# A change to a kernel

A Trainium2 kernel in raw Bass. Each change is traced through the code before it is run; then its result is given, and at the end why.

## The inputs

From the reference program:

~~~python
D_MODEL = 1024
BATCH = 1
SEQ = 256
DEPTH = 2
N_MIXERS = 4
Q_BLOCK = 128
GATHER_CHUNK = 16
MAX_POS_OFFSET = 4096
MLA_HEADS = 8
MLA_NOPE = 128
MLA_ROPE = 64
MLA_V = 128
MLA_Q_RANK = 256
MLA_KV_RANK = 256
ROPE_BASE = 10000.0
MOBA_HEADS = 8
MOBA_HD = 128
MOBA_BLOCK = 256
MOBA_TOPK = 3
NSA_HEADS = 8
NSA_GROUPS = 2
NSA_HD = 128
NSA_CMP_LEN = 32
NSA_CMP_STRIDE = 16
NSA_SEL_BLOCK = 64
NSA_SEL_TOPN = 16
NSA_WINDOW = 512
NSA_FORCE_BONUS = 100.0
SB_HEADS = 8
SB_HD = 128
D_FF = 2816
CONV_W = 3
LN_EPS = 1e-5
RMS_EPS = 1e-6
NEG = -1e30
TINY = 1e-30
DEEPNORM_ALPHA = (2 * DEPTH) ** 0.25
DEEPNORM_BETA = (8 * DEPTH) ** -0.25
HEAD_DIM = 64
A_Q_HEADS = 8
A_KV_HEADS = 2
A_GROUP = A_Q_HEADS // A_KV_HEADS
WINDOW = 128
BLOCK = 128
B_HEADS = 8
A_WIDTH = A_Q_HEADS * HEAD_DIM
A_KV_WIDTH = A_KV_HEADS * HEAD_DIM
B_WIDTH = B_HEADS * HEAD_DIM
ATTN_WIDTH = A_WIDTH + B_WIDTH
ATTN_IN = sum(ATTN_SPLITS)
REL_BUCKETS = 32
REL_MAX_EXACT = 16
REL_MAX_DIST = 128
LRU_BLOCKS = 8
def setup_inputs(seed=0):
    out = dict(first_inputs(seed))
    for name, value in second_inputs(seed + 1).items():
        if name != "x":
            out[name + "_2"] = value
    return out
def setup_inputs(seed=0):
    import zlib
    import numpy as np
    out = dict(_drawn_inputs(seed))
    spreads = {}
    factors = {'ffn_conv_b': 8.0,
     'mla_q_norm': 8.0,
     'mla_kv_norm': 8.0,
     'rel_bias_2': 8.0,
     'norm_g_2': 7.186,
     'ada_b_2': 3.603,
     'attn_sinks_2': 64.0,
     'attn_b_f_2': 4.105,
     'lru_conv_b_2': 6.17,
     'lru_w_a_2': 3.219,
     'lru_b_a_2': 64.0,
     'lru_b_x_2': 33.728}
    for name, (base, spread) in spreads.items():
        noise = np.random.default_rng([zlib.crc32(name.encode()), seed]).standard_normal(out[name].shape)
        drawn = base * np.exp(spread * noise) if base else spread * noise
        out[name] = __import__('jax').numpy.asarray(drawn.astype(out[name].dtype))
    for name, factor in factors.items():
        out[name] = (out[name] * factor).astype(out[name].dtype)
    return out
~~~

## The kernel

This version passes the check below. Parts that the changes do not touch are left out, as marked.

~~~python
from contextlib import ExitStack
import numpy as np
import concourse.bass as bass
from concourse import mybir
P = 128
D = 1024
KT = D // P
S = 256
QB = S // P
DFF = 2816
FT = DFF // P
FI = FT // 2
HEADS = 8
NOPE, ROPE, VD = 128, 64, 128
MLA_RANK = 256
# ... lines 16 to 21 left out
CAUSAL = P + S
# ... lines 23 to 29 left out
ACT = mybir.ActivationFunctionType
AX = mybir.AxisListType
F32 = mybir.dt.float32
F32R = mybir.dt.float32r
I32 = mybir.dt.int32
RAW = 3
UNITS = 6
# ... lines 37 to 43 stand in the diff
VZ = 10
C_ID, C_SWAP32, C_SWAP64, C_DUP, C_DUPS = (i * P for i in range(5))
C_MASK = 5 * P
C_COL = C_MASK + CAUSAL
C_SELF, C_SEL1 = C_COL + 6, C_COL + 14
C_BUCKET = C_COL + 22
C_END = C_BUCKET + 2 * S
PB = [
    [("c", 8), ("c_2", 8), ("q_norm", 2), ("kv_norm", 2), ("norm_g", 16), ("final_g", 8), ("conv2_w", 32),
     ("conv2_b", 8), ("b_a", 8), ("b_x", 8), ("lam", 8)],
# ... lines 54 to 89 left out
def weight_stream(w):
    out = []
    def cols(key, src, n0, n=256, copies=1):
        out.append((key, [(src[:, n0:n0 + n].rearrange("(k p) c -> p k c", p=P), i * n) for i in range(copies)],
                    n * copies))
    def rows2(name, src):
        for m in range(4):
            out.append(((name, m), [(src[m * 256:(m + 1) * 256, :].rearrange("(k p) c -> p k c", p=P), 0)], D))
    def ffn(i):
        for it in range(FI + 1):
            if it < FI:
                cols(("ffa", i, it), w["ffn_w_in"][i], it * 256)
                cols(("ffb", i, it), w["ffn_w_in"][i], DFF + it * 256)
            if it:
                src = w["ffn_w_out"][i][(it - 1) * 256:it * 256, :]
                out.append((("ffo", i, it - 1), [(src.rearrange("(k p) c -> p k c", p=P), 0)], 1024))
    mla_in = w["mla_w_in"][0]
    cols(("mla_in", 0), mla_in, 0)
    cols(("mla_in", 1), mla_in, 256)
    cols(("mla_in", 2), mla_in, 512, 64)
    for j in range(2):
        for name, width in (("uq", 768), ("ukv", 1024)):
            src = w[f"mla_w_{name}"][0][:, j * width:(j + 1) * width]
            if name == "uq":
                src = src.rearrange("(k p) (h c) -> p k h c", p=P, h=4)
                out.append(((name, j), [(src[:, k:k + 1, :, a:b], at) for k in range(2)
                                        for a, b, at in ((0, NOPE, 0), (NOPE, NOPE + ROPE, 4 * NOPE))], width))
            else:
                out.append(((name, j), [(src.rearrange("(k p) c -> p k c", p=P), 0)], width))
    rows2("mla_o", w["mla_w_o"][0])
    ffn(0)
    for part in range(3):
        for m in range(4):
            cols(("moba_in", part * 4 + m), w["moba_w_in"][0], part * 1024 + m * 256)
# ... lines 124 to 126 left out
    cols(("a_kv", 0), ain, 512)
    cols(("f", 0), ain, 2304, 8, 2)
    for m in range(2):
        cols(("a_q", m), ain, m * 256)
    for m in range(2):
        cols(("b_q", m), ain, 768 + m * 256)
    for m in range(2):
        cols(("b_k", m), ain, 1280 + m * 256)
    for m in range(2):
        cols(("b_v", m), ain, 1792 + m * 256)
    for m in range(4):
        cols(("a_gate", m), ain, 2312 + m * 256)
    rows2("attn_o", w["attn_w_out_2"][0])
# ... lines 140 to 151 stand in the diff
    mod, ada = w["mod_w"], w["ada_w_2"]
    out = []
    def rows(g, parts):
        for k in range(KT):
            out.append((g, k, [(src[k * P:(k + 1) * P, a:b], at) for src, a, b, at in parts]))
    groups = [
        [(mod[0], 0, 2048, 0)], [(mod[0], 2048, 4096, 0)], [(mod[0], 4096, 5120, 0)], [(mod[0], 5120, 6144, 0)],
# ... lines 159 to 164 left out
    for g in range(len(groups)):
        rows(g, groups[g])
    return out
def build(nc, w, consts, out):
    chunks = weight_stream(w)
    chunk_of = {key: n for n, (key, _, _) in enumerate(chunks)}
    row_tiles = [2 if key[0] in ("uq", "ukv", "ffo", "mla_o", "moba_o", "attn_o", "lru_o") else KT
                 for key, _, _ in chunks]
    length = [k * width for k, (_, _, width) in zip(row_tiles, chunks)]
    mods = modulation_stream(w)
    NG = 1 + max(g for g, _, _ in mods)
    NU = 2 * len(chunks)
    def unit0(*key):
# ... lines 178 to 184 stand in the diff
    mod_landed, count = [], [0] * MODRAW
    for n, (_, _, parts) in enumerate(mods):
        if n in early:
            mod_landed.append(16)
        else:
            count[mod_slot[n]] += 16 * len(parts)
            mod_landed.append(count[mod_slot[n]])
    with ExitStack() as ctx:
# ... lines 193 to 195 left out
        def sem(name):
            if name not in sems:
                sems[name] = ctx.enter_context(nc.semaphore(name))
            return sems[name]
        raw = sb("raw", [P, RAW, 2 * UL])
# ... lines 201 to 203 left out
        h_hi = sb("h_hi", [P, KT * S], F32R)
        h_lo = sb("h_lo", [P, KT * S], F32R)
        o_hi = sb("o_hi", [P, KT * S], F32R)
        o_lo = sb("o_lo", [P, KT * S], F32R)
# ... lines 208 to 210 left out
        qz = sb("qz", [P, KT * S])
        kk = sb("kk", [P, 12 * S])
        vv = sb("vv", [P, 2 * 12 * P])
        of = sb("of", [P, KT * S])
        bias = sb("bias", [P, 8 * S])
        prob = sb("prob", [P, SD * CAUSAL])
        probT = sb("probT", [P, 2 * CAUSAL])
        cst = sb("cst", [P, C_BUCKET])
        cols = sb("cols", [P, 5 * P])
        modc = sb("modc", [P, NG * 16])
        lncol = sb("lncol", [P, 12 * KT])
# ... lines 222 to 231 left out
        bank = [ctx.enter_context(nc.psum_tensor(f"bank{i}", [P, 512], F32)) for i in range(8)]
        def tiles(t, a, b):
            return t[:, a * S:b * S]
# ... lines 235 to 242 left out
        def vtile(t, n, a=0, b=P):
            return vv[:, (t * 12 + n) * P + a:(t * 12 + n) * P + b]
        prow = kk[:, 0:5 * P]
        cos, sin, pos, angle = (tiles(bias, i, i + 1) for i in (0, 1, 6, 7))
        dist = bias[:, 2 * S:2 * S + CAUSAL]
        turns = bias[:, 4 * S:5 * S]
        pos_i = vv[:, 2048:2048 + S].bitcast(I32)
        alibi = [vv[:, (t * 12 + 8) * P:(t * 12 + 8) * P + CAUSAL] for t in range(2)]
# ... lines 251 to 257 left out
        modacc = [of[:, :] if g in (3, 5, 7) else kk[:, 8 * S:12 * S] if g == 2 else
                  vv[:, 8 * S:12 * S] if g == 10 else modsum[:, :] for g in range(NG)]
        mod_width = [max(sum(src.shape[1] for src, _ in parts) for h, _, parts in mods if h == g) for g in range(NG)]
        mod_end = [1 + max(n for n, (h, _, _) in enumerate(mods) if h == g) for g in range(NG)]
# ... lines 262 to 265 left out
        def qrows(t, h):
            return qz[:, t * D + 512 * h:t * D + 512 * h + 512]
        gain_row = [bias[:, 4 * S:8 * S], bias[:, 4 * S:8 * S], vv[:, 0:D], vv[:, 0:D]]
        offset_row = [vv[:, 0:D], kk[:, 8 * S:12 * S], vv[:, D:2 * D], vv[:, D:2 * D]]
        final_row = kk[:, 8 * S:12 * S]
        last_unit = [unit0("mla_o", 3) + 1, unit0("ffo", 0, FI - 1) + 1, unit0("moba_o", 3) + 1,
                     unit0("ffo", 1, FI - 1) + 1, unit0("attn_o", 3) + 1, unit0("lru_o", 3) + 1]
# ... lines 273 to 276 left out
        turn_index = {n: i for i, n in enumerate(sorted((0, 1, 2, 4, 5)))}
# ... lines 278 to 288 left out
        pcol = {}
        for b, rows in enumerate(PB):
            at = b * P
            for name, n in rows:
                pcol[name] = cols[:, at:at + n]
                at += n
        c_act = small[:, 0:16]
        lam8 = small[:, 16:24]
# ... lines 297 to 306 left out
        def raw_unit(u):
            n = u // 2
            half_len = length[n] // 2
            return raw[:, n % RAW, (u % 2) * half_len:(u % 2 + 1) * half_len]
        HEAD = {"mla": 0, "moba": 8, "swa": 16, "fgt": 24}
        SCALE = {"mla": (NOPE + ROPE) ** -0.5, "moba": 128 ** -0.5, "swa": HD2 ** -0.5, "fgt": HD2 ** -0.5}
        turn_keys = [("moba_in", i) for i in range(12)]
        turn_keys += [("a_kv", 0), ("f", 0)] + [(n, m) for n in ("a_q", "b_q", "b_k", "b_v") for m in range(2)]
# ... lines 315 to 320 stand in the diff
        @block.sync
        def _(sp):
            for i, name in enumerate(("c", "c_2")):
                sp.dma_start(prow[8 * i:8 * i + 8, 0:P],
                             w[name].rearrange("a (n q) -> (a n) q", q=P)).then_inc(sem("c_in"), 16)
            sp.dma_start(cst[:, C_ID:C_ID + P], consts[:, C_ID:C_ID + P]).then_inc(sem("ident_in"), 16)
            sp.dma_start(pos_i, w["positions"].broadcast_to([P, S])).then_inc(sem("pos_in"), 16)
            sp.dma_start(posq_i[:, :], w["positions"][0].rearrange("(t p) -> p t", p=P), allow_slow_non_contiguous=True).then_inc(sem("pos_in"), 16)
            sp.dma_start(cst[:, P:C_BUCKET], consts[:, P:C_BUCKET]).then_inc(sem("const_in"), 16)
            sp.dma_start(prob[0:BUCKETS + 1, 0:2 * S],
                         consts[0:BUCKETS + 1, C_BUCKET:C_END]).then_inc(sem("buckets_in"), 16)
            for n in early:
                sp.dma_start(early_slot(n), mods[n][2][0][0]).then_inc(sem(f"mod_early{n}"), 16)
            sp.dma_start(x[:, :].rearrange("p (t f) -> p t f", t=2),
                         w["x"][0].rearrange("(t p) f -> p t f", p=P)).then_inc(sem("x_in"), 16)
            sp.dma_start(sinks[:, :], w["attn_sinks_2"].broadcast_to([P, 8])).then_inc(sem("attn_in"), 16)
            for i in range(2):
                sp.dma_start(bf[8 * i:8 * i + 8, :], w["attn_b_f_2"].rearrange("a b -> b a"), allow_slow_non_contiguous=True).then_inc(
                    sem("attn_in"), 16)
            for n, (key, parts, width) in enumerate(chunks):
                if n < RAW:
                    sp.wait_ge(sem("mod_summed"), early[n] + 1)
                else:
                    sp.wait_ge(sem("w_lo_ready"), 2 * (n - RAW) + 2)
                dst = raw[:, n % RAW, 0:length[n]].rearrange("p (k c) -> p k c", c=width)
                rows = row_tiles[n] // 2
                for i, (src, at) in enumerate(parts):
# ... lines 348 to 353 stand in the diff
                                         src[:, j * rows:(j + 1) * rows]).then_inc(sem(f"w_in{n % RAW}_{j}"), 16)
            for t in range(2):
                for h in range(2):
                    sp.wait_ge(sem("out_rows"), 2 * t + h + 1)
                    sp.dma_start(out[0, t * P:(t + 1) * P, 512 * h:512 * h + 512], qrows(t, h)).then_inc(
                        sem("stored"), 16)
            sp.wait_ge(sem("stored"), 64)
        N_PARAM = sum(len(rows) for rows in PB) - 2
        @block.gpsimd
        def _(pool):
# ... lines 364 to 375 left out
            modulation(early[-1] + 1, KT)
# ... lines 377 to 379 left out
            modulation(KT, 4 * KT)
# ... lines 381 to 388 left out
            modulation(4 * KT, 7 * KT - 1)
            for h in range(2, HEADS):
                alibi_table(h)
                if h in (4, 7):
                    n = 7 * KT - 1 + (h - 4) // 3
                    modulation(n, n + 1)
            modulation(7 * KT + 1, 8 * KT)
# ... lines 396 to 399 left out
            pool.wait_ge(sem("q_rotated"), 2)
            for a in range(0, P, SKEW):
                src = bass.AP(ebias.tensor, P - 1 - a, [[CAUSAL - 1, SKEW], [SKEW * CAUSAL, 8], [1, S]])
                pool.dma_start(grid(bias[a:a + SKEW, :], 8), src).then_inc(sem("bias_in"), 16)
            modulation(8 * KT, 8 * KT + VZ)
            pool.wait_ge(sem("x_updated"), 4)
# ... lines 406 to 413 stand in the diff
        def _(pe):
            fold_n = [0]
            def start_unit(u):
                pe.wait_ge(sem("w_hi_ready"), u + 1)
                pe.wait_ge(sem("w_lo_ready"), u + 1)
            def feature_product(dst, u, cut, a_hi, a_lo, first, last):
                pe.matmul(dst, cut(hi(u)), a_hi, start=first, stop=False, skip_group_check=True)
                pe.matmul(dst, cut(hi(u)), a_lo, start=False, stop=False, skip_group_check=True)
                return pe.matmul(dst, cut(lo(u)), a_hi, start=False, stop=last, skip_group_check=True)
# ... lines 423 to 426 left out
            def columns_chunk(key, dst, a, width=256, e=None, heads=None):
                u0 = unit0(*key)
                step = min(width, P)
                for u in (u0, u0 + 1):
                    start_unit(u)
                    for k in range(4):
                        kt = 4 * (u - u0) + k
                        if e is not None:
                            pe.wait_ge(sem("h_ready"), 8 * e + kt + 1)
                        if heads is not None:
                            pe.wait_ge(sem("o_ready"), heads[kt])
                        for f in range(width // step):
                            at = k * width + f * step
                            ins = feature_product(dst[0:step, f * S:(f + 1) * S], u,
                                                  lambda r: r[:, at:at + step], tiles(a[0], kt, kt + 1),
                                                  tiles(a[1], kt, kt + 1), kt == 0 and f == 0, kt == KT - 1)
                    if u == u0:
                        ins.then_inc(sem("w_used"), 1)
                return ins
            def end_chunk(ins):
                ins.then_inc(sem("w_used"), 1)
            def turn(key):
                n = turn_of[key]
                if n >= 4:
                    pe.wait_ge(sem("turn_read"), n - 3)
                return bank[n % 4]
            def fold(g, b, parts=range(4)):
                pe.wait_ge(sem("mod_summed"), mod_end[g])
                for part in parts[:mod_width[g] // (4 * P)]:
# ... lines 456 to 458 left out
                    if part in row_parts.get(g, ()):
# ... lines 460 to 467 left out
            def norm_turns(n):
                src = x if norm_src[n] == "x" else qz
                i = turn_index[n]
                for t in range(2):
                    for m in range(KT):
# ... lines 473 to 483 left out
            def attention(kind, scores, value, pair):
                h0 = HEAD[kind]
                for t in range(HEADS + 3):
                    if t < HEADS:
# ... lines 488 to 492 left out
                        for i, (q, k) in enumerate(ops):
# ... lines 494 to 533 left out
            def out_projection(name, g=None, parts=range(4)):
                u0 = unit0(name, 0)
# ... lines 536 to 555 left out
            def ffn(l):
                for i in range(FI + 1):
# ... lines 558 to 572 left out
                    if i:
                        u0 = unit0("ffo", l, i - 1)
# ... lines 575 to 584 left out
                        else:
# ... lines 586 to 592 left out
                            row_block(unit0("ffo", l, FI - 2) + 1, (o_hi, o_lo), held, 1, 1, False, False).then_inc(sem("w_used"), 1)
                            row_block(u0, (o_hi, o_lo), slot(u0), 1, 1, False, False).then_inc(sem("w_used"), 1)
                            row_block(u0 + 1, (o_hi, o_lo), slot(u0 + 1), 1, 1, False, True).then_inc(sem("w_used"), 1)
# ... lines 596 to 640 left out
            for j in range(2):
                u0 = unit0("uq", j)
# ... lines 643 to 668 left out
                u0 = unit0("ukv", j)
# ... lines 670 to 690 left out
            attention("mla",
                      lambda h: [(tiles(qz, h, h + 1), tiles(kk, h, h + 1)),
                                 (tiles(of, h // 2, h // 2 + 1), tiles(of, 6 + h % 2, 7 + h % 2))],
# ... lines 694 to 700 left out
            for i in range(8):
                end_chunk(columns_chunk(("moba_in", i), turn(("moba_in", i)), (h_hi, h_lo), e=None if i else 2))
                if i >= 6:
                    fold(5, (5, 6), (0, 1) if i == 6 else (2, 3))
            def token_chunk(key):
                b = turn(key)
                u0 = unit0(*key)
                for u in (u0, u0 + 1):
                    start_unit(u)
                    for k in range(4):
                        kt = 4 * (u - u0) + k
                        for t in range(2):
                            at = kt * S + t * P
                            ins = token_product(b[:, t * S:(t + 1) * S], u, lambda r: r[:, k * 256:(k + 1) * 256],
                                                h_hi[:, at:at + P], h_lo[:, at:at + P], kt == 0 and t == 0,
                                                kt == KT - 1)
                    if u == u0:
                        ins.then_inc(sem("w_used"), 1)
                end_chunk(ins)
            for i in range(8, 12):
                token_chunk(("moba_in", i))
            pe.wait_ge(sem("turn_read"), 12)
            attention("moba", lambda h: [(tiles(qz, h, h + 1), tiles(kk, h, h + 1))],
# ... lines 724 to 729 left out
            key = ("a_kv", 0)
            end_chunk(columns_chunk(key, turn(key), (h_hi, h_lo), e=4))
            key = ("f", 0)
            end_chunk(columns_chunk(key, turn(key), (h_hi, h_lo), 16))
            fold(8, (5, 6))
            for name in ("a_q", "b_q"):
                for m in range(2):
                    end_chunk(columns_chunk((name, m), turn((name, m)), (h_hi, h_lo)))
            pe.wait_ge(sem("turn_read"), turn_of[("a_kv", 0)] + 1)
# ... lines 739 to 743 left out
            for m in range(2):
                end_chunk(columns_chunk(("b_k", m), turn(("b_k", m)), (h_hi, h_lo)))
            for m in range(2):
                token_chunk(("b_v", m))
            pe.wait_ge(sem("turn_read"), turn_of[("b_v", 1)] + 1)
            pe.wait_ge(sem("akv_spread"), 8)
            attention("swa",
                      lambda h: [(tiles(qz, h // 2, h // 2 + 1), tiles(kk, h // 4 * 2 + h % 2, h // 4 * 2 + h % 2 + 1))],
# ... lines 752 to 756 left out
            attention("fgt",
                      lambda h: [(tiles(qz, 4 + h // 2, 5 + h // 2), tiles(kk, 4 + h, 5 + h)),
                                 (rstd[:, S:2 * S], tiles(bias, h, h + 1))],
                      lambda h, t: vtile(t, 4 + h), True)
            pe.wait_ge(sem("shifted"), 32)
            for m in range(4):
                key = ("a_gate", m)
                end_chunk(columns_chunk(key, turn(key), (h_hi, h_lo)))
            pe.wait_ge(sem("turn_read"), turn_of[("a_gate", 1)] + 1)
            fold(9, (2, 3))
            out_projection("attn_o")
            norm_turns(5)
# ... lines 769 to 795 stand in the diff
            nxt = [0]
            def ahead(u):
                while nxt[0] <= min(u, NU - 1):
                    v = nxt[0]
                    act.wait_ge(sem(f"w_in{v // 2 % RAW}_{v % 2}"), landed[v // 2])
                    if v >= UNITS:
                        act.wait_ge(sem("w_used"), v - UNITS + 1)
                    act.activation(hi(v), raw_unit(v), ACT.Copy).then_inc(sem("w_hi_ready"), 1)
                    nxt[0] += 1
            def product(*key):
                u = unit0(*key) + 1
                ahead(u + AHEAD)
                act.wait_ge(sem("w_used"), u + 1)
            def h_high(e, m, src):
                act.activation(tiles(h_hi, m, m + 1), tiles(src, m, m + 1), ACT.Identity,
                               bias=lncol[:, 16 * e + 8 + m:16 * e + 9 + m],
                               scale=lncol[:, 16 * e + m:16 * e + m + 1]).then_inc(sem("h_hi_ready"), 1)
# ... lines 813 to 821 left out
            def squares(n, t, h, centre=False):
                if centre:
                    ins = act.activation(qrows(t, h), xrows(t, h), ACT.Square, bias=nst(t, N_PIVOT),
# ... lines 825 to 834 left out
            def root(n, t):
                act.wait_ge(stage("squared", n), 4 * order(n) + 2 * t + 2)
                act.wait_ge(stage("offset_ready", n), 2 * order(n) + t + 1)
                act.activation(nst(t, N_STD), nst(t, N_SQ + 1), ACT.Sqrt, bias=nst(t, N_OFF), scale=1.0 / D).then_inc(
                    stage("rooted", n), 1)
            def normed(n, t, h):
                act.wait_ge(stage("recip_ready", n), 2 * order(n) + t + 1)
                if norm_src[n] == "x":
                    ins = act.activation(xrows(t, h), xrows(t, h), ACT.Identity, bias=nst(t, N_NB), scale=nst(t, N_R))
                else:
                    ins = act.activation(qrows(t, h), xrows(t, h), ACT.Copy, scale=nst(t, N_R))
                ins.then_inc(sem("xn_act"), 1)
            def evict(n):
                e, i = norm_h[n], turn_index[n]
                def high(m):
                    act.wait_ge(sem("h_evicted"), 8 * i + m + 1)
                    act.activation(tiles(h_hi, m, m + 1), tiles(hf, m, m + 1), ACT.Copy).then_inc(
                        sem("h_hi_act"), 1)
                act.wait_ge(sem("coefs"), e + 1)
                for m in range(KT):
                    if m % 2 == 0:
                        act.wait_ge(sem("xn_turned"), 4 * i + m // 2 + 1)
                    act.activation(tiles(hf, m, m + 1), h_slot(m), ACT.Identity,
                                   bias=lncol[:, 16 * e + 8 + m:16 * e + 9 + m],
                                   scale=lncol[:, 16 * e + m:16 * e + m + 1]).then_inc(sem("h_evicted"), 1)
                    if m and m % 2 == 0:
                        high(m - 1)
                high(KT - 1)
# ... lines 863 to 907 left out
            def attention(kind, pair, first_unit):
# ... lines 909 to 911 left out
                for t in range(HEADS + 3):
                    if t < HEADS:
# ... lines 914 to 921 left out
                        if kind == "swa":
                            act.activation(st[:, 8:10], st[:, 2:4], ACT.Exp,
                                           bias=sinks[:, t:t + 1]).then_inc(sem("sink_ready"), 1)
                    if 1 <= t < HEADS + 1:
# ... lines 926 to 929 left out
                        act.activation(p[:, 0:P], p[:, 0:P], ACT.Copy, scale=st[:, 6:7]).then_inc(
                            sem("prob_part"), 1)
                        act.activation(p[:, P:CAUSAL], p[:, P:CAUSAL], ACT.Copy, scale=st[:, 7:8]).then_inc(
# ... lines 933 to 953 left out
            def ffn(l):
                w2, cb = pcol[f"conv_w{l}"], pcol[f"conv_b{l}"]
                for i in range(FI):
                    n = l * FI + i
                    product("ffa", l, i)
                    for t in range(2):
                        f = 2 * i + t
                        s = 2 * (n % 2) + t
                        act.activation(tiles(conv, s, s + 1), bank[0][:, t * S:(t + 1) * S], ACT.Identity,
                                       bias=cb[:, f:f + 1], scale=w2[:, 2 * FT + f:2 * FT + f + 1]).then_inc(
# ... lines 964 to 979 left out
            act.activation(c_act, bank[3][:, 0:16], ACT.Silu).then_inc(sem("c_act"), 1)
# ... lines 981 to 1006 left out
            for m in range(4):
                act.wait_ge(sem("x_turned"), 2 * m + 2)
                act.activation(tiles(qz, 2 * m, 2 * m + 2), bank[4 + m][:, :], ACT.Copy).then_inc(sem("x_copied"), 1)
            act.wait_ge(sem("bias_turned"), 1)
            act.activation(probT[0:8, 0:2 * S], bank[3][0:8, :], ACT.Copy, scale=1 / SCALE["swa"]).then_inc(
# ... lines 1012 to 1020 left out
            for j in range(2):
# ... lines 1022 to 1026 left out
                act.activation(tiles(rstd, j, j + 1), bank[3][:, j * S:(j + 1) * S], ACT.Sqrt, bias=RMS_EPS,
                               scale=1.0 / MLA_RANK).then_inc(sem("c_rooted"), 1)
# ... lines 1029 to 1034 left out
            act.activation(sin, sin, ACT.Sin, scale=const(C_COL + 1)).then_inc(sem("rotary"), 1)
            for j in range(2):
                product("uq", j)
                act.activation(tiles(qz, 4 * j, 4 * j + 2), bank[5][:, :], ACT.Copy).then_inc(sem("uq_copied"), 1)
                act.activation(tiles(qz, 4 * j + 2, 4 * j + 4), bank[6][:, :], ACT.Copy).then_inc(sem("uq_copied"), 1)
                if j:
                    act.wait_ge(sem("q_rotated"), 1)
                act.activation(tiles(of, 4, 6), bank[7][:, :], ACT.Copy).then_inc(sem("uq_copied"), 1)
# ... lines 1043 to 1048 left out
                for t in range(2):
                    at = (t * 12 + 4 * j) * P
                    act.activation(vv[:, at:at + 4 * P], bank[2 + 2 * t][:, :], ACT.Copy).then_inc(
# ... lines 1052 to 1061 left out
            def turned(key):
                product(*key)
                return bank[turn_of[key] % 4]
            for i in range(8):
                b = turned(("moba_in", i))
                dst = qz if i < 4 else kk
                act.activation(tiles(dst, 2 * (i % 4), 2 * (i % 4) + 2), b[:, :], ACT.Copy).then_inc(
                    sem("turn_read"), 1)
# ... lines 1070 to 1073 left out
            for i in range(4):
                b = turned(("moba_in", 8 + i))
                dst = vv[:, :].rearrange("p (t f) -> p t f", t=2)[:, :, 2 * i * P:(2 * i + 2) * P]
                act.activation(dst, grid(b[:, :], 2), ACT.Copy).then_inc(sem("turn_read"), 1)
            attention("moba", False, unit0("moba_o", 0))
            ln_rows(2)
            sqrt_table()
            ahead(last_unit[2] + TAIL)
# ... lines 1082 to 1086 left out
            b = turned(("a_kv", 0))
            act.activation(tiles(kk, 8, 10), b[:, :], ACT.Copy).then_inc(sem("turn_read"), 1)
            b = turned(("f", 0))
            act.wait_ge(sem("attn_in"), 16 * 3)
            act.activation(prob[0:16, 0:S], b[0:16, 0:S], ACT.Identity, bias=bf[:, :]).then_inc(sem("turn_read"), 1)
            for i, name in enumerate(("a_q", "b_q")):
                for m in range(2):
                    b = turned((name, m))
                    at = 4 * i + 2 * m
                    act.activation(tiles(qz, at, at + 2), b[:, :], ACT.Copy).then_inc(sem("turn_read"), 1)
            act.wait_ge(sem("f_abs"), 1)
            act.activation(prob[0:16, 2 * S:3 * S], prob[0:16, S:2 * S], ACT.Exp, scale=-1.0).then_inc(
# ... lines 1099 to 1101 left out
            for m in range(2):
                b = turned(("b_k", m))
                dst = grid(kk[:, (4 + 4 * m) * S:(8 + 4 * m) * S], 2)
                act.activation(dst[:, :, 0:S], grid(b[:, :], 2), ACT.Copy, scale=half[0]).then_inc(
                    sem("bk_low"), 1)
                act.activation(dst[:, :, S:2 * S], grid(b[:, :], 2), ACT.Copy, scale=half[1]).then_inc(
                    sem("turn_read"), 1)
            act.wait_ge(sem("vv_zero"), 1)
            for m in range(2):
                b = turned(("b_v", m))
                for o in range(2):
                    src = b[:, :].rearrange("p (t i o f) -> p t i o f", t=2, i=2, o=2)[:, :, :, o, :]
                    dst = vv[:, :].rearrange("p (t i o f) -> p t i o f", t=2, i=6, o=2)
                    dst = dst[:, :, 2 + 2 * m:4 + 2 * m, o, o * 64:(o + 1) * 64]
                    for t in range(2):
                        last = act.activation(dst[:, t], src[:, t], ACT.Copy)
                        last.then_inc(sem("turn_read" if o and t else "bv_part"), 1)
            attention("swa", True, unit0("a_gate", 0))
            act.wait_ge(sem("lam_abs"), 1)
            act.activation(small[:, 48:56], small[:, 40:48], ACT.Exp, scale=-1.0).then_inc(
                sem("lam_exp"), 1)
            attention("fgt", True, unit0("a_gate", 0))
            for m in range(4):
                b = turned(("a_gate", m))
                if m >= 2:
                    act.wait_ge(sem("head_gated"), m - 1)
                act.activation(prob[:, (m % 2) * 512:(m % 2 + 1) * 512], b[:, :], ACT.Silu).then_inc(
                    sem("turn_read"), 1)
                act.wait_ge(sem("head_gated"), m + 1)
                act.activation(tiles(o_hi, 2 * m, 2 * m + 2), tiles(of, 2 * m, 2 * m + 2), ACT.Copy).then_inc(
                    sem("o_hi_ready"), 1)
            sqrt_table()
            ahead(last_unit[4] + TAIL)
            rms_norm(5, 4)
            gate_bias(5)
            for m in range(4):
                b = turned(("xr", m))
                for t in range(2):
                    f = 2 * m + t
                    act.activation(tiles(kk, f, f + 1), b[:, t * S:(t + 1) * S], ACT.Identity,
                                   bias=pcol["conv2_b"][:, f:f + 1],
                                   scale=pcol["conv2_w"][:, 24 + f:25 + f]).then_inc(sem("xc_started"), 1)
                if m == 1:
                    act.wait_ge(sem("h_ready"), 48)
                    act.dma_start(final_row, w["final_g_2"].rearrange("(o f) -> o f", o=1).broadcast_to(
                        [P, D])).then_inc(sem("final_in"), 16)
# ... lines 1148 to 1185 stand in the diff
        @block.vector
        def _(dve):
            nxt, mod_n, fold_n, chain = [0], [0], [0], [0]
            def link(ins):
                chain[0] += 1
                ins.then_inc(sem("vec_step"), 1)
                dve.wait_ge(sem("vec_step"), chain[0])
            def magnitude(dst, src):
                return dve.scalar_tensor_tensor(dst, src, -1.0, src, ALU.mult, ALU.max)
            def ahead(u):
                while nxt[0] <= min(u, NU - 1):
                    v = nxt[0]
                    dve.wait_ge(sem("w_hi_ready"), v + 1)
                    dve.tensor_tensor(lo(v), raw_unit(v), hi(v).bitcast(F32), ALU.subtract).then_inc(
                        sem("w_lo_ready"), 1)
                    nxt[0] += 1
            def product(*key):
                u = unit0(*key) + 1
                ahead(u + AHEAD)
                dve.wait_ge(sem("w_used"), u + 1)
# ... lines 1206 to 1209 left out
            def modulate(count):
                for n in range(mod_n[0], mod_n[0] + count):
                    g, k, _ = mods[n]
# ... lines 1213 to 1226 left out
                mod_n[0] += count
            def fold(g, b, parts=range(4)):
                width = mod_width[g] // (4 * P)
                rows = row_parts.get(g, ())
                for part in parts[:width]:
# ... lines 1232 to 1234 left out
                    if part in rows:
# ... lines 1236 to 1243 left out
                own = [part for part in range(width) if part not in rows]
                if not own or own[-1] not in parts:
# ... lines 1246 to 1249 left out
                link(dve.tensor_tensor(modc[:, at:at + n], modc[:, at:at + n], pcol[name][:, r:r + n], ALU.add))
            def mod8(g, half):
                return modc[:, 16 * g + 8 * half:16 * g + 8 * half + 8]
            def coefficients(e, shift, scale, gain=None, offset=None):
                cs, ct = lncol[:, 16 * e:16 * e + 8], lncol[:, 16 * e + 8:16 * e + 16]
                link(dve.tensor_scalar(cs, scale, 1.0, None, ALU.add))
# ... lines 1256 to 1267 left out
            def h_low(e, m):
                dve.wait_ge(sem("h_full"), 8 * e + m + 1)
                dve.wait_ge(sem("h_hi_ready"), 8 * e + m + 1)
                dve.tensor_tensor(tiles(h_lo, m, m + 1), tiles(hf, m, m + 1),
                                  tiles(h_hi, m, m + 1).bitcast(F32), ALU.subtract).then_inc(sem("h_ready"), 1)
            def out_projection(name, after=lambda i: None):
                u0 = unit0(name, 0)
# ... lines 1275 to 1319 left out
            def low(n):
                i = turn_index[n]
                for m in range(KT):
# ... lines 1323 to 1329 left out
                    dve.tensor_tensor(tiles(h_lo, m, m + 1), tiles(hf, m, m + 1),
                                      tiles(h_hi, m, m + 1).bitcast(F32), ALU.subtract).then_inc(sem("h_ready"), 1)
# ... lines 1332 to 1555 left out
            dve.tensor_scalar(tiles(of, 7, 8), tiles(kk, 7, 8), half[1], None, ALU.mult).then_inc(
# ... lines 1557 to 1611 left out
            dve.wait_ge(sem("turn_read"), turn_of[("f", 0)] + 1)
            v = prob[0:16, 0:S]
            magnitude(prob[0:16, S:2 * S], v).then_inc(sem("f_abs"), 1)
# ... lines 1615 to 1633 left out
            product("b_k", 0)
            modulate(1)
            dve.wait_ge(sem("f_exp"), 1)
            q, r = prob[0:16, 3 * S:4 * S], of[0:16, 0:S]
            log1p(q, prob[0:16, 2 * S:3 * S], (prob[0:16, S:2 * S], r))
            product("b_k", 1)
# ... lines 1640 to 1645 left out
            for m in range(2):
                product("b_v", m)
            dve.wait_ge(sem("bias_in"), 16 * (P // SKEW))
            dve.wait_ge(sem("attn_in"), 16 * 3)
            attention("swa", True, unit0("a_gate", 0), (),
                      lambda t: (tiles(bias, t, t + 1)[:, P:S], tiles(bias, t, t + 1)))
            for h in range(HEADS):
                dve.tensor_scalar(tiles(bias, h, h + 1), rstd[:, 0:S], const(C_SELF + h), const(C_SEL1 + h),
                                  ALU.mult, ALU.add).then_inc(sem("decay_ready"), 1)
            lam, lab, lex = pcol["lam"], small[:, 40:48], small[:, 48:56]
            magnitude(lab, lam).then_inc(sem("lam_abs"), 1)
            attention("fgt", True, unit0("a_gate", 0), (2, 5), causal)
# ... lines 1658 to 1661 left out
            link(dve.tensor_scalar(lam8, small[:, 80:88], -LRU_C, None, ALU.mult))
            def o_low(src, m, count):
                dve.wait_ge(sem("o_hi_ready"), count + m + 1)
                dve.tensor_tensor(tiles(o_lo, 2 * m, 2 * m + 2), tiles(src, 2 * m, 2 * m + 2),
                                  tiles(o_hi, 2 * m, 2 * m + 2).bitcast(F32), ALU.subtract).then_inc(
                                      sem("o_ready"), 1)
            for m in range(5):
                if m < 4:
                    product("a_gate", m)
                    dve.wait_ge(sem("turn_read"), turn_of[("a_gate", m)] + 1)
                    dve.wait_ge(sem("pair_read"), 8)
                    dve.tensor_tensor(tiles(of, 2 * m, 2 * m + 2), tiles(of, 2 * m, 2 * m + 2),
                                      prob[:, (m % 2) * 512:(m % 2 + 1) * 512], ALU.mult).then_inc(
                                          sem("head_gated"), 1)
                if m:
                    o_low(of, m - 1, 16)
# ... lines 1678 to 1680 left out
            coefficients(5, mod8(9, 0), mod8(9, 1), pcol["norm_g"][:, 8:16])
# ... lines 1682 to 1688 left out
            cw = pcol["conv2_w"]
            def xc_low(m):
                dve.wait_ge(sem("xc_hi"), m + 1)
                dve.tensor_tensor(tiles(o_lo, 2 * m, 2 * m + 2), tiles(kk, 2 * m, 2 * m + 2),
                                  tiles(o_hi, 2 * m, 2 * m + 2).bitcast(F32), ALU.subtract).then_inc(
                                      sem("xc_ready"), 1)
            for m in range(4):
                product("xr", m)
                b = bank[turn_of[("xr", m)] % 4]
# ... lines 1698 to 1706 left out
                        if j:
                            link(ins)
                        else:
                            ins.then_inc(sem("xc_full"), 1)
                dve.nop().then_inc(sem("turn_read"), 1)
                if m:
# ... lines 1713 to 1753 stand in the diff
            for t in range(2):
                for h in range(2):
                    dve.scalar_tensor_tensor(qrows(t, h), xrows(t, h), nst(t, N_R), final_row[:, 512 * h:512 * h + 512],
                                             ALU.mult, ALU.mult).then_inc(sem("out_rows"), 1)
INPUTS = ["x", "c", "positions", "mod_w", "mod_b", "ln_g", "ln_b", "ffn_w_in", "ffn_conv_w", "ffn_conv_b",
          "ffn_w_out", "mla_w_in", "mla_q_norm", "mla_w_uq", "mla_kv_norm", "mla_w_ukv", "mla_w_o", "moba_w_in",
# ... lines 1760 to 1778 left out
~~~

## The check

Each version is built for the chip and then run in the instruction-level simulator with its race detector on. The run must end, and the outputs must be finite and agree with the reference within bounds. A version can fail by a data race, a semaphore race, a deadlock, NaN or inf, wrong values, a read of memory that it has not written, or a refusal by the build. The simulator fills memory that was never written with NaN and refuses most reads of bytes that still belong to an earlier tile.

## Change 1, to the kernel above

~~~diff
--- before.py
+++ after.py
@@ -37,7 +37,6 @@
 UL = 1024
 AHEAD = UNITS - 1
 MODRAW = 2
-LRU_EARLY = 1
 SD = 3
 SKEW = 8
 TAIL = 3
@@ -140,12 +139,11 @@
     lin = w["lru_w_in_2"][0]
     for m in range(4):
         cols(("xr", m), lin, m * 256)
-    for m in range(LRU_EARLY):
-        cols(("l_gate", m), lin, 1024 + m * 256)
-    for name in ("a", "x"):
-        out.append(((f"w_{name}", 0), [(w[f"lru_w_{name}_2"][0].rearrange("n w v -> w n v"), 0)], 128))
-    for m in range(LRU_EARLY, 4):
-        cols(("l_gate", m), lin, 1024 + m * 256)
+    a_and_x = [w[f"lru_w_{name}_2"][0].rearrange("n w v -> w n v") for name in ("a", "x")]
+    for i in range(2):
+        out.append((("wax", i), [(src[:, 4 * i:4 * i + 4], 0) for src in a_and_x], 128))
+        for m in ((0,), (1, 2, 3))[i]:
+            cols(("l_gate", m), lin, 1024 + m * 256)
     rows2("lru_o", w["lru_w_out_2"][0])
     return out
 def modulation_stream(w):
@@ -178,7 +176,7 @@
         return 2 * chunk_of[key]
     landed, count = [], [0] * RAW
     for n, (key, parts, _) in enumerate(chunks):
-        count[n % RAW] += 16 * (2 if key[0] == "uq" else len(parts))
+        count[n % RAW] += 16 * {"uq": 2, "wax": 1}.get(key[0], len(parts))
         landed.append(count[n % RAW])
     early = range(MODRAW, MODRAW + RAW + 1)
     mod_slot = [n % MODRAW for n in range(len(mods))]
@@ -315,6 +313,8 @@
         turn_keys += [("a_gate", m) for m in range(4)] + [("xr", m) for m in range(4)]
         turn_keys += [("l_gate", m) for m in range(4)]
         turn_of = {key: n for n, key in enumerate(turn_keys)}
+        gate_banks = [[(4, 5), (6, 7)], [(1, 2), (3, 4)]]
+        l_gate_banks = [0, 5, 6, 2]
         def early_slot(n):
             return raw[:, n - MODRAW, :] if n < MODRAW + RAW else vv[:, 0:2048]
         block = ctx.enter_context(nc.Block())
@@ -348,6 +348,8 @@
                     if key[0] == "uq":
                         to = dst[:, i // 2, at:at + 4 * src.shape[3]].rearrange("p (h c) -> p h c", h=4)
                         sp.dma_start(to, src[:, 0]).then_inc(sem(f"w_in{n % RAW}_{i // 2}"), 16)
+                    elif key[0] == "wax":
+                        sp.dma_start(dst[:, i * rows:(i + 1) * rows, :], src).then_inc(sem(f"w_in{n % RAW}_{i}"), 16)
                     else:
                         for j in range(2):
                             sp.dma_start(dst[:, j * rows:(j + 1) * rows, at:at + src.shape[2]],
@@ -406,8 +408,8 @@
             pool.memset(vv[:, :], 0.0).then_inc(sem("vv_zero"), 1)
             modulation(8 * KT + VZ, len(mods))
             for i in range(2):
-                pool.wait_ge(sem("rg_read"), 8 + 4 * i + 4)
-                pool.wait_ge(sem("xc_ready"), 4)
+                pool.wait_ge(sem("rg_read"), 8 * i + 8)
+                pool.wait_ge(sem("xc_ready"), 2 * i + 2)
                 pool.tensor_tensor(tiles(vv, 4 * i, 4 * i + 4), tiles(vv, 4 * i, 4 * i + 4),
                                    tiles(kk, 4 * i, 4 * i + 4), ALU.mult).then_inc(sem("ix_ready"), 1)
         @block.tensor
@@ -769,27 +771,30 @@
             for m in range(4):
                 key = ("xr", m)
                 end_chunk(columns_chunk(key, turn(key), (h_hi, h_lo), e=None if m else 5))
-            for m in range(LRU_EARLY):
-                key = ("l_gate", m)
-                end_chunk(columns_chunk(key, turn(key), (h_hi, h_lo)))
-            pe.wait_ge(sem("turn_read"), turn_of[("l_gate", LRU_EARLY - 1)] + 1)
-            for i, name in enumerate(("w_a", "w_x")):
-                u0 = unit0(name, 0)
-                for u in (u0, u0 + 1):
+            def gates(i):
+                for j in range(2):
+                    u = unit0("wax", i) + j
                     start_unit(u)
                     for k in range(4):
-                        n = 4 * (u - u0) + k
-                        if i == 0:
+                        n = 4 * i + k
+                        if j == 0 and k % 2 == 0:
                             pe.wait_ge(sem("xc_ready"), n // 2 + 1)
-                        ins = feature_product(bank[4 * i + n // 2][:, (n % 2) * S:(n % 2 + 1) * S], u,
+                        ins = feature_product(bank[gate_banks[i][j][k // 2]][:, (k % 2) * S:(k % 2 + 1) * S], u,
                                               lambda r: r[:, k * P:(k + 1) * P], tiles(o_hi, n, n + 1),
                                               tiles(o_lo, n, n + 1), True, True)
                     ins.then_inc(sem("w_used"), 1)
+            gates(0)
+            pe.wait_ge(sem("turn_read"), turn_of[("xr", 0)] + 1)
+            columns_chunk(("l_gate", 0), bank[l_gate_banks[0]], (h_hi, h_lo))
+            pe.wait_ge(sem("turn_read"), turn_of[("xr", 3)] + 1)
+            pe.wait_ge(sem("rg_read"), 2)
+            gates(1)
             pe.wait_ge(sem("rg_read"), 8)
-            for m in range(LRU_EARLY, 4):
-                key = ("l_gate", m)
-                end_chunk(columns_chunk(key, turn(key), (h_hi, h_lo)))
+            columns_chunk(("l_gate", 1), bank[l_gate_banks[1]], (h_hi, h_lo))
+            columns_chunk(("l_gate", 2), bank[l_gate_banks[2]], (h_hi, h_lo))
             pe.wait_ge(sem("rg_read"), 16)
+            columns_chunk(("l_gate", 3), bank[l_gate_banks[3]], (h_hi, h_lo))
+            pe.wait_ge(sem("turn_read"), turn_of[("l_gate", 2)] + 1)
             out_projection("lru_o", 10)
         @block.scalar
         def _(act):
@@ -1148,38 +1153,45 @@
                 act.wait_ge(sem("xc_full"), 2 * m + 2)
                 act.activation(tiles(o_hi, 2 * m, 2 * m + 2), tiles(kk, 2 * m, 2 * m + 2), ACT.Copy).then_inc(
                     sem("xc_hi"), 1)
-            for m in range(LRU_EARLY):
-                b = turned(("l_gate", m))
-                act.activation(prob[:, m * 512:(m + 1) * 512], b[:, :], ACT.Silu).then_inc(sem("turn_read"), 1)
-            for i, (name, dst, pb) in enumerate((("w_a", qz, "b_a"), ("w_x", vv, "b_x"))):
-                product(name, 0)
-                for n in range(KT):
-                    act.activation(tiles(dst, n, n + 1), bank[4 * i + n // 2][:, (n % 2) * S:(n % 2 + 1) * S],
-                                   ACT.Sigmoid, bias=pcol[pb][:, n:n + 1]).then_inc(sem("rg_read"), 1)
-            ahead(unit0("l_gate", LRU_EARLY) + AHEAD)
+            def decay(i):
+                a, b = 4 * i, 4 * i + 4
+                act.wait_ge(sem("rate_ready"), 4 * i + 4)
+                act.activation(tiles(bias, a, b), tiles(qz, a, b), ACT.Tanh).then_inc(sem("rate_tanh"), 1)
+                act.wait_ge(sem("rate_tanh"), i + 1)
+                act.activation(tiles(of, a, b), tiles(qz, a, b), ACT.Exp, scale=2.0).then_inc(sem("decay_exp"), 1)
+                act.wait_ge(sem("decay_exp"), 2 * i + 1)
+                act.activation(tiles(qz, a, b), tiles(qz, a, b), ACT.Exp).then_inc(sem("decay_exp"), 1)
             for i in range(2):
-                act.wait_ge(sem("rate_ready"), 4 * i + 4)
-                act.activation(tiles(bias, 4 * i, 4 * i + 4), tiles(qz, 4 * i, 4 * i + 4), ACT.Tanh).then_inc(
-                    sem("rate_tanh"), 1)
-                act.wait_ge(sem("rate_tanh"), i + 1)
-                act.activation(tiles(of, 4 * i, 4 * i + 4), tiles(qz, 4 * i, 4 * i + 4), ACT.Exp,
-                               scale=2.0).then_inc(sem("decay_exp"), 1)
-                act.wait_ge(sem("decay_exp"), 2 * i + 1)
-                act.activation(tiles(qz, 4 * i, 4 * i + 4), tiles(qz, 4 * i, 4 * i + 4), ACT.Exp).then_inc(
-                    sem("decay_exp"), 1)
-            ahead(unit0("l_gate", LRU_EARLY) + 1 + AHEAD)
+                product("wax", i)
+                for j, (dst, pb) in enumerate(((qz, "b_a"), (vv, "b_x"))):
+                    for k in range(4):
+                        n = 4 * i + k
+                        act.activation(tiles(dst, n, n + 1),
+                                       bank[gate_banks[i][j][k // 2]][:, (k % 2) * S:(k % 2 + 1) * S], ACT.Sigmoid,
+                                       bias=pcol[pb][:, n:n + 1]).then_inc(sem("rg_read"), 1)
+                ahead(unit0("l_gate", i) + AHEAD)
+                decay(i)
+                ahead(unit0("l_gate", i) + 1 + AHEAD)
             for i in range(2):
                 act.wait_ge(sem("ratio_ready"), i + 1)
                 act.activation(tiles(of, 4 * i, 4 * i + 4), tiles(of, 4 * i, 4 * i + 4), ACT.Sqrt,
                                scale=-1.0).then_inc(sem("input_root"), 1)
-            for m in range(LRU_EARLY, 4):
-                b = turned(("l_gate", m))
-                act.wait_ge(sem("ix_ready"), 2)
-                act.activation(tiles(kk, 2 * m, 2 * m + 2), b[:, :], ACT.Silu).then_inc(sem("turn_read"), 1)
-            for m in range(4):
+            def gate_out(m):
+                product("l_gate", m)
+                act.wait_ge(sem("ix_ready"), m // 2 + 1)
+                act.activation(tiles(kk, 2 * m, 2 * m + 2), bank[l_gate_banks[m]][:, :], ACT.Silu).then_inc(
+                    sem("turn_read"), 1)
+            def gated_high(m):
                 act.wait_ge(sem("l_gated"), m + 1)
                 act.activation(tiles(o_hi, 2 * m, 2 * m + 2), tiles(kk, 2 * m, 2 * m + 2), ACT.Copy).then_inc(
                     sem("o_hi_ready"), 1)
+            gate_out(0)
+            gate_out(1)
+            gate_out(2)
+            gated_high(0)
+            gate_out(3)
+            for m in range(1, 4):
+                gated_high(m)
             sqrt_table()
             ahead(last_unit[5] + TAIL)
             rms_norm(6, 5)
@@ -1713,41 +1725,38 @@
                     xc_low(m - 1)
                 modulate(1)
             xc_low(3)
-            product("l_gate", LRU_EARLY - 1)
-            product("w_a", 0)
-            for n in range(KT):
-                dve.wait_ge(sem("rg_read"), n + 1)
-                dve.tensor_scalar(tiles(qz, n, n + 1), tiles(qz, n, n + 1), lam8[:, n:n + 1], None,
-                                  ALU.mult).then_inc(sem("rate_ready"), 1)
-            product("w_x", 0)
-            ahead(unit0("l_gate", LRU_EARLY) + AHEAD)
             for i in range(2):
                 a, b = 4 * i, 4 * i + 4
+                ahead(unit0("wax", i) + 1 + AHEAD)
+                for k in range(4):
+                    n = 4 * i + k
+                    dve.wait_ge(sem("rg_read"), 8 * i + k + 1)
+                    dve.tensor_scalar(tiles(qz, n, n + 1), tiles(qz, n, n + 1), lam8[:, n:n + 1], None,
+                                      ALU.mult).then_inc(sem("rate_ready"), 1)
+                ahead(unit0("l_gate", i) + AHEAD)
                 dve.wait_ge(sem("decay_exp"), 2 * i + 2)
                 dve.scalar_tensor_tensor(tiles(of, a, b), tiles(of, a, b), 1.0, tiles(bias, a, b), ALU.add,
                                          ALU.mult).then_inc(sem("ratio_ready"), 1)
-            ahead(unit0("l_gate", LRU_EARLY) + 1 + AHEAD)
-            for i in range(2):
-                a, b = 4 * i, 4 * i + 4
-                dve.wait_ge(sem("input_root"), i + 1)
-                dve.wait_ge(sem("ix_ready"), i + 1)
-                link(dve.tensor_tensor(tiles(vv, a, b), tiles(vv, a, b), tiles(of, a, b), ALU.mult))
-                for m in range(4 * i, 4 * i + 4):
-                    dve.tensor_tensor_scan(tiles(bias, m, m + 1), tiles(qz, m, m + 1), tiles(vv, m, m + 1), 0.0,
+                ahead(unit0("l_gate", i) + 1 + AHEAD)
+            ahead(unit0("l_gate", 2) + AHEAD)
+            for m in range(4):
+                if m % 2 == 0:
+                    a, b = 2 * m, 2 * m + 4
+                    dve.wait_ge(sem("input_root"), m // 2 + 1)
+                    dve.wait_ge(sem("ix_ready"), m // 2 + 1)
+                    link(dve.tensor_tensor(tiles(vv, a, b), tiles(vv, a, b), tiles(of, a, b), ALU.mult))
+                for n in (2 * m, 2 * m + 1):
+                    dve.tensor_tensor_scan(tiles(bias, n, n + 1), tiles(qz, n, n + 1), tiles(vv, n, n + 1), 0.0,
                                            ALU.mult, ALU.add).then_inc(sem("scanned"), 1)
-            for m in range(LRU_EARLY, 4):
-                product("l_gate", m)
-            for m in range(5):
-                if m == 4:
-                    o_low(kk, 3, 20)
-                    continue
+                if m in (1, 2):
+                    ahead(unit0("l_gate", 2) + m + AHEAD)
                 dve.wait_ge(sem("turn_read"), turn_of[("l_gate", m)] + 1)
                 dve.wait_ge(sem("scanned"), 2 * m + 2)
-                dve.tensor_tensor(tiles(kk, 2 * m, 2 * m + 2),
-                                  tiles(kk, 2 * m, 2 * m + 2) if m >= LRU_EARLY else prob[:, m * 512:(m + 1) * 512],
+                dve.tensor_tensor(tiles(kk, 2 * m, 2 * m + 2), tiles(kk, 2 * m, 2 * m + 2),
                                   tiles(bias, 2 * m, 2 * m + 2), ALU.mult).then_inc(sem("l_gated"), 1)
                 if m:
                     o_low(kk, m - 1, 20)
+            o_low(kk, 3, 20)
             out_projection("lru_o", lambda i: fold(10, (0, 1)) if i == 2 else None)
             rms_norm(6, 5)
             dve.wait_ge(sem("final_in"), 16)
~~~

### Trace

1. Hunks in order.
 - Constants: `LRU_EARLY` goes.
 - `weight_stream`: order becomes xr0-3, wax0, l_gate0, wax1, l_gate1, 2, 3, lru_o. Each wax chunk holds four blocks of a and four of x.
 - `landed`: wax counts 16 per half.
 - New tables `gate_banks` and `l_gate_banks = [0, 5, 6, 2]`.
 - SP: a wax branch writes half i and increments `w_in{slot}_{i}`.
 - Pool: thresholds on `rg_read` and `xc_ready`.
 - PE: `gates(i)`, direct `columns_chunk` calls on banks 0, 5, 6, 2, and new waits.
 - ACT: `decay`, `gate_out`, `gated_high`.
 - DVE: reordered rates, scans and gating, with `ahead` in place of `product`.

2. wax load. Width 128 and `row_tiles` 8 give length 1024, halves of 512. `rows` = 4, so part 0 fills k 0-3 and part 1 fills k 4-7. The source `[:, 4 * i:4 * i + 4]` is [128, 4, 128] and the destination is the same shape. Each half semaphore gets 16 and `landed` adds 16. `raw_unit` gives unit 0 = a, unit 1 = x, and `gates` reads `r[:, k * P:(k + 1) * P]` for block n = 4i+k. The counts agree.

3. Turn numbers. moba 0-11, a_kv 12, f 13, a_q 14-15, b_q 16-17, b_k 18-19, b_v 20-21, a_gate 22-25, xr 26-29, l_gate 30-33. The xr banks are 2, 3, 0, 1. l_gate0 now goes to bank 0, whose last holder is xr2 (turn 28), yet PE waits for `turn_of[("xr", 0)] + 1` = 27. Can PE overwrite bank 0 while xr2 is being read? `gates(0)` runs first and at n=2 waits `xc_ready` >= 2. That increment comes from `xc_low(1)`, which DVE issues in trip m=2 after the xr2 bank reads and after `dve.nop()`. The Trainium skill's PSUM page states that the VectorE queue is strict FIFO, so those reads precede it. The ACT reads of xr2 feed kk, which DVE then builds on; the DVE wait for them is in left-out lines. The printed order covers the DVE side, whatever the weak threshold of 27.

4. Banks of the gates. `gates(0)`: 4, 5 for a and 6, 7 for x. `gates(1)`: 1, 2 and 3, 4. Before it stands `rg_read` >= 2 (n=0,1 of bank 4 read), and its own `xc_ready` >= 3, raised by `xc_low(2)` after the xr3 bank reads, covers the xr banks. l_gate1 and l_gate2 in banks 5, 6 wait `rg_read` >= 8, all of i=0. l_gate3 in bank 2 waits 16, all of i=1. The bank reuse holds.

5. Pool. `rg_read` >= 8i+8 means both the a and x sigmoids of half i are done. `xc_ready` >= 2i+2 covers kk tiles 4i..4i+3. kk is then overwritten by `gate_out(m)` after `ix_ready` >= m//2+1, which matches the half being read.

6. `w_used` accounting. `columns_chunk` increments only under `if u == u0: ins.then_inc(sem("w_used"), 1)`. The second unit's increment comes from `def end_chunk(ins): ins.then_inc(sem("w_used"), 1)`. The removed lines read `end_chunk(columns_chunk(key, turn(key), (h_hi, h_lo)))`. The new ones read `columns_chunk(("l_gate", 0), bank[l_gate_banks[0]], (h_hi, h_lo))`, with no `end_chunk` in any of the four. Does a later increment make up the count, or does something wait for it?

7. Let V = first unit of wax0, `w_used` = V after xr. Units: wax0 V, V+1; lg0 V+2, V+3; wax1 V+4, V+5; lg1 V+6, V+7; lg2 V+8, V+9; lg3 V+10, V+11; lru_o from V+12.
 PE values:
 - after `gates(0)`: V+2
 - after lg0: V+3
 - after `gates(1)`: V+5
 - after lg1: V+6
 - after lg2: V+7
 - after lg3: V+8
 With `end_chunk` the last would be V+12.

8. ACT, i=0. `product("wax", 0)`: ahead(V+6) needs `w_used` >= V+1, then waits V+2. `ahead(unit0("l_gate", 0) + AHEAD)` is V+7, needing V+2. `ahead` to V+8 needs V+3, reached after lg0's first half.

9. ACT, i=1. `product("wax", 1)`: u = V+5, ahead(V+10) needs V+5, reached after `gates(1)`. It then waits V+6. PE passes `rg_read` >= 8 (i=0 is read), finds units V+6.. prepared, and lg1's first half gives V+6. ACT goes on to `rg_read` 16. ahead(V+11) needs V+6, ahead(V+12) needs V+7, which lg2's first half gives. No stop yet; the deficit only delays.

10. `gate_out(0)`: waits V+4, met. `gate_out(1)`: u = V+7, ahead(V+12) done, waits `w_used` >= V+8. PE has passed `rg_read` >= 16, and lg3's first half raises V+8. Met.

11. `gate_out(2)`: u = V+9, `ahead(V+14)`. Unit V+13 needs `w_used` >= V+8, met. Unit V+14 needs `v - UNITS + 1` = V+9. PE stands at V+8 after lg3, and its next line is `pe.wait_ge(sem("turn_read"), turn_of[("l_gate", 2)] + 1)` = 33. `turn_read` is 30 after xr, 31 and 32 after `gate_out(0)` and `gate_out(1)`. The 33rd increment is the activation inside `gate_out(2)`, behind the stopped `ahead`. So ACT waits for a PE increment that follows PE's wait for ACT.

12. Can another engine break this cycle? Printed `w_used` increments are all PE instructions, and PE is stopped in its own queue. DVE increments `turn_read` only in the xr trips here. In its m=2 trip DVE itself needs `turn_read` 33. Nothing frees either side, on any schedule.

13. Does the short count let a wait pass too early before that? Each `w_used` value is now reached at its unit or later, never sooner, so slot reuse in hi and lo stays safe. The remaining ACT and DVE changes: `decay(i)` writes bias and of tiles 4i.. after `rate_ready` 4i+4. `gated_high(0)` overwrites o_hi 0-1 after both gate products. Scans take vv after `link`. The DVE `o_low(kk, m - 1, 20)` sequence keeps counts 21..24. No fault there.

14. Weighing. The bank 0 threshold is the place most likely to be taken for a race, but `xc_ready` >= 2 covers it. The missing `end_chunk` on the four l_gate chunks leaves `w_used` at V+8 where ACT needs V+9, while PE waits for `turn_read` 33. This is certain and is expected to be met before any output is stored: a deadlock.

Verdict before the run: it deadlocks (chance of passing: 3 in 100).

### Result

The version deadlocked.

~~~text
DeadlockException: Deadlock detected!
simulate(): machine quiescent with 7 timeline(s) still parked — deadlock:
  Core 0: ACT waits for PE, PE waits for ACT.
  Core 0: ACT is stuck at I-8761 (Activation, kernel.py:808): w_used (Sem149) is 238 and must be >= 239. PE I-6932 (Matmult, kernel.py:428) would add 1, but comes 13 instructions after I-6919, where PE is stuck; 7 more instructions would add to it.
  Core 0: PE is stuck at I-6919 (EventSemaphore, just before kernel.py:426): turn_read (Sem174) is 32 and must be >= 33. ACT I-8764 (Activation, kernel.py:1182) would add 1, but comes 2 instructions after I-8761, where ACT is stuck; 1 more instruction would add to it.
  Core 0: SP is stuck at I-449 (DMACopy, kernel.py:360): out_rows (Sem119) is 0 and must be >= 1. DVE I-11216 (TensorScalarPtr, kernel.py:1765) would add 1, but comes 41 instructions after I-11146, where DVE is stuck; 3 more instructions would add to it.
  Core 0: DVE is stuck at I-11146 (TensorTensor, kernel.py:1211): w_hi_ready (Sem147) is 244 and must be >= 245. ACT I-8761 (Activation, kernel.py:808) would add 1, but ACT is stuck at it; 5 more instructions would add to it.
  Core 0: PL is stuck at I-11234 (EventSemaphore, just after kernel.py:413): barrier_Pool_Activation_PE_DVE_SP_gather (Sem96) is 0 and must be >= 4. ACT I-11225 (Drain, just after kernel.py:843) would add 1, but comes 30 instructions after I-8761, where ACT is stuck; 3 more instructions would add to it.
~~~

## Trying a fix

Steps 6, 7 and 11 found it: with V = 230, ACT's `w_used` 238 against 239 is V+8 against V+9 for unit 244, and PE's `turn_read` 32 against 33 closes the cycle. Each of the four `l_gate` calls needs `end_chunk` to count its second unit.

~~~diff
--- before.py
+++ after.py
@@ -786,13 +786,13 @@
             gates(0)
             pe.wait_ge(sem("turn_read"), turn_of[("xr", 0)] + 1)
-            columns_chunk(("l_gate", 0), bank[l_gate_banks[0]], (h_hi, h_lo))
+            end_chunk(columns_chunk(("l_gate", 0), bank[l_gate_banks[0]], (h_hi, h_lo)))
             pe.wait_ge(sem("turn_read"), turn_of[("xr", 3)] + 1)
             pe.wait_ge(sem("rg_read"), 2)
             gates(1)
             pe.wait_ge(sem("rg_read"), 8)
-            columns_chunk(("l_gate", 1), bank[l_gate_banks[1]], (h_hi, h_lo))
-            columns_chunk(("l_gate", 2), bank[l_gate_banks[2]], (h_hi, h_lo))
+            end_chunk(columns_chunk(("l_gate", 1), bank[l_gate_banks[1]], (h_hi, h_lo)))
+            end_chunk(columns_chunk(("l_gate", 2), bank[l_gate_banks[2]], (h_hi, h_lo)))
             pe.wait_ge(sem("rg_read"), 16)
-            columns_chunk(("l_gate", 3), bank[l_gate_banks[3]], (h_hi, h_lo))
+            end_chunk(columns_chunk(("l_gate", 3), bank[l_gate_banks[3]], (h_hi, h_lo)))
             pe.wait_ge(sem("turn_read"), turn_of[("l_gate", 2)] + 1)
             out_projection("lru_o", 10)
~~~

The four chunks now add eight, so `w_used` reaches V+12 before PE waits for `turn_read` 33. `gate_out(2)` needs V+10 and can supply that count; `gate_out(3)` needs V+12. Each increment sits on a unit's last product, so slots are not freed early. The risk is a fault hidden behind the stop: banks that the left-out lines of `out_projection` use. It seems minor. Chance of passing: 85 in 100.

The patched version passed the check.

The run confirms that the stop is gone and that the risk named in the forecast did not show; the patched version was not run on a chip. The patch cures the fault: it adds the missing increments and adds no wait. The increment could also stand in the four calls as `.then_inc(sem("w_used"), 1)`. No wrap was tested alone. The doubt about `out_projection` rested on left-out lines.

## Why change 1 failed

The deciding rule is in the code: waits of the form `v - UNITS + 1` assume one `w_used` increment per unit, and `columns_chunk` gives only the first of a chunk's two. Before the change, `end_chunk` around every printed call supplied the second. A chip would hang too (not run), since the Trainium skill's page on debugging hangs names an unsatisfiable set of semaphore waits as a cause.

The trace in hindsight. The trace's prediction was right; steps 6, 7 and 11 decide the case and hold.

Step 12's wait for 33 in DVE's m=2 trip is in the code; the message shows DVE parked one trip before it. At m=1, `ahead(unit0("l_gate", 2) + m + AHEAD)` reaches unit V+14 = 244, which needs `w_hi_ready` 245, the value in the message.

Step 3 left ACT's reads of the `xr` 2 bank to left-out lines. The patched version keeps the same threshold of 27 and was accepted by the simulator.

To carry over. When a change replaces calls that were wrapped in a helper such as `end_chunk`, check which increments the wrapper carried, and recount the shared semaphore at each later wait on it. Here the earlier waits were met, some only by a later unit's increment, and the first that the short count could not meet needed V+9, not the full V+12.
